# A change to a kernel

A Trainium2 kernel in raw Bass. Each change is traced through the code before it is run; then its result is given, and at the end why.

## The inputs

From the reference program:

~~~python
D_MODEL = 1024
BATCH = 1
SEQ = 1024
DEPTH = 2
DEC_BATCH = 1
DEC_SEQ = 64
PAST_LEN = 128
CHUNK = 64
PLE_DIM = 256
ALPHA = (2 * DEPTH) ** 0.25
BETA = (8 * DEPTH) ** -0.25
NORM_EPS = 1e-5
A_WIDTH = D_MODEL // 2
A_BLOCKS = 8
A_BLOCK_DIM = A_WIDTH // A_BLOCKS
A_CONV = 4
A_C = 8.0
B_HEADS = 4
B_HEAD_DIM = 128
B_WIDTH = B_HEADS * B_HEAD_DIM
B_CONV = 4
C_HEAD_DIM = 64
C_WIDTH = D_MODEL // 2
C_HEADS = C_WIDTH // C_HEAD_DIM
C_DECAY_LORA = 64
C_AAA_LORA = 64
C_GATE_LORA = 128
C_LNX_EPS = 64e-5
C_PROJ = 3 * C_WIDTH + C_DECAY_LORA + C_AAA_LORA + C_GATE_LORA
D_HEADS = 4
D_Q_LORA = 384
D_KV_LORA = 256
D_NOPE = 128
D_ROPE = 64
D_V = 128
D_WIDTH = D_HEADS * D_V
D_PROJ = D_Q_LORA + D_KV_LORA + D_ROPE
MLA_SCALE = (D_NOPE + D_ROPE) ** -0.5
ROPE_THETA = 10000.0
Q_BLOCK = 128
D_FF = 2816
FFN_CONV = 3
IN0 = 2 * A_WIDTH + 4 * B_WIDTH + 2 * B_HEADS
IN1 = C_PROJ + D_PROJ
kernel_name = 'hybrid_streaming_encoder_step'
~~~

The reference program's inputs, by name, type and shape:

~~~text
x_prompt: float32 [1, 1024, 1024]
x_sample: float32 [1, 64, 1024]
state_a_conv: float32 [1, 3, 512]
state_a_h: float32 [1, 512]
state_b_conv: float32 [1, 3, 1536]
state_b_s: float32 [1, 4, 128, 128]
state_c_shift: float32 [1, 1, 1792]
state_c_s: float32 [1, 8, 64, 64]
cache_d_ckv: float32 [1, 128, 256]
cache_d_krope: float32 [1, 128, 64]
state_ffn_conv: float32 [2, 1, 2, 5632]
p_prompt: float32 [2, 1, 1024, 256]
p_sample: float32 [2, 1, 64, 256]
w_in0: float32 [1024, 3080]
a_conv_w: float32 [4, 512]
a_conv_b: float32 [512]
a_w_r: float32 [8, 64, 64]
a_b_r: float32 [512]
a_w_i: float32 [8, 64, 64]
a_b_i: float32 [512]
a_lambda: float32 [512]
b_conv_w: float32 [4, 1536]
b_a_log: float32 [4]
b_dt_bias: float32 [4]
b_norm_g: float32 [128]
w_out0: float32 [1024, 1024]
w_in1: float32 [1024, 2496]
c_mu: float32 [1792]
c_w0: float32 [512]
c_w2: float32 [64, 512]
c_a0: float32 [512]
c_a2: float32 [64, 512]
c_g2: float32 [128, 512]
c_k_k: float32 [512]
c_k_a: float32 [512]
c_r_k: float32 [8, 64]
c_lnx_g: float32 [512]
c_lnx_b: float32 [512]
d_qa_g: float32 [384]
d_w_qb: float32 [384, 768]
d_kva_g: float32 [256]
d_w_kvb: float32 [256, 1024]
w_out1: float32 [1024, 1024]
ln_mix_g: float32 [2, 1024]
ln_mix_b: float32 [2, 1024]
ffn_w_up: float32 [2, 1024, 5632]
ffn_conv_w: float32 [2, 3, 5632]
ffn_conv_b: float32 [2, 5632]
ffn_w_down: float32 [2, 2816, 1024]
ln_ffn_g: float32 [2, 1024]
ln_ffn_b: float32 [2, 1024]
ple_w_gate: float32 [2, 1024, 1024]
ple_b_gate: float32 [2, 1024]
ple_w_proj: float32 [2, 256, 1024]
~~~

## The kernel

This version passes the check below. Parts that the changes do not touch are left out, as marked.

~~~python
def _np():
    import numpy as np
    return np
def column_plan():
    names = [("a_conv_w0", 4), ("a_conv_w1", 4), ("a_conv_w2", 4), ("a_conv_w3", 4)]
    plan, at = {}, 0
    for name, n in [("conv0_w0", 16), ("conv0_w1", 16), ("conv0_w2", 16), ("conv0_w3", 16), ("conv0_b", 16),
                    ("a_b_r", 4), ("a_b_i", 4), ("a_lambda", 4), ("b_norm_g", 1), ("c_mu", 14), ("c_w0", 4), ("c_a0", 4),
                    ("c_k_k", 4), ("c_k_a", 4), ("c_r_k", 4), ("c_lnx_g", 4), ("c_lnx_b", 4), ("d_qa_g", 3), ("d_kva_g", 2)]:
        plan[name] = at
        at += n
    for layer in range(2):
# ... lines 13 to 18 left out
    plan, at = {}, 0
# ... lines 20 to 27 left out
    plan, at = {}, 0
# ... lines 29 to 32 left out
S0, P0, NT = 4, 72, 1096
def lay_out(inp):
# ... lines 35 to 74 left out
    w1 = a["w_in1"]
# ... lines 76 to 91 left out
    def col(v):
        return np.asarray(v).reshape(-1, 128).T
    cp, ncol = column_plan()
    columns = np.zeros((128, ncol), f32)
# ... lines 96 to 113 left out
    sp, nsmall = small_plan()
# ... lines 115 to 145 left out
    inv = (f32(10000.0) ** (-np.arange(32, dtype=f32) / f32(32))).astype(f32)
# ... lines 147 to 167 left out
def gather(r):
    np = _np()
    op, _ = out_plan()
    def rows(v, at, n):
        return np.ascontiguousarray(v[:, :, at:at + n].transpose(2, 1, 0).reshape(1, n, -1))
# ... lines 173 to 178 left out
    for at in (3, 0):
        out.append(rows(conv[:, 0:4], at, 3))
    for at in (1, 0):
        out.append(rows(h, at, 1)[0])
    for at in (3, 0):
# ... lines 184 to 186 left out
    for at in (1, 0):
# ... lines 188 to 193 left out
    for at in (2, 0):
        out.append(np.stack([rows(f[:, i * 44:(i + 1) * 44], at, 2) for i in range(2)]))
    return tuple(out)
def build(nc, io, NU):
# ... lines 198 to 203 left out
    NB, BW = 4, NT // 4
    TILE = NT * 4
    cp, NCOL = column_plan()
# ... lines 207 to 212 left out
    with ctx:
        def sb(name, shape, dt=F32):
            return ctx.enter_context(nc.sbuf_tensor(name, shape, dt))
        def sem(name):
            return ctx.enter_context(nc.semaphore(name))
# ... lines 218 to 220 left out
        COL = sb("COL", [128, NCOL])
        SMALL = sb("SMALL", [128, NSMALL])
        KEPT = sb("KEPT", [128, NKEPT])
        EPS = sb("EPS", [128, 4])
# ... lines 225 to 228 left out
        KOC = [sb("KOC%d" % p, [128, 4]) for p in range(2)]
        base = -(-nc.sbuf_base // 32) * 32
        SLAB = (nc.sbuf_usable_end - base) // 32 * 32
        PS = ctx.enter_context(nc.psum_tensor("PS", [128, 8, 512], F32))
        def at(name, shape, offset, dt=F32):
            assert offset % 32 == 0
            n = 4
            for x in shape[1:]:
                n *= x
            assert offset + n <= SLAB, (name, offset + n, SLAB)
            return nc.alloc_sbuf_tensor_at(name, shape, dt, offset=base + offset)
        XH = at("XH", [128, 8, NT], 0, F32R)
        XL = at("XL", [128, 8, NT], 8 * TILE, F32R)
        AR = 16 * TILE
# ... lines 243 to 293 left out
        place = [AR]
        def room(name, shape, dt=F32):
            t, n = at(name, shape, place[0], dt), 4
            for x in shape[1:]:
                n *= x
            place[0] += -(-n // 32) * 32
            return t
# ... lines 301 to 320 stand in the diff
        def col(name, j=0):
            return COL[:, cp[name] + j:cp[name] + j + 1]
        def col_at(name, j):
            return COL[:, ds(cp[name] + j, 1)]
        BETA = BETA36[:, :].rearrange("p (c h) -> p c h", h=4)
        PSBA = PS[:, 7, 0:72].rearrange("p (c j) -> p c j", j=8)
        def col4(name):
            return COL[:, cp[name]:cp[name] + 4]
# ... lines 329 to 334 stand in the diff
        hi_split, unit_split = sem("hi_split"), sem("unit_split")
        unit_done, part_done = sem("unit_done"), sem("part_done")
        slot_act, slot_dve = sem("slot_act"), sem("slot_dve")
# ... lines 338 to 368 left out
        swapped, kr_done, kr_out, qkv_read = sem("swapped"), sem("kr_done"), sem("kr_out"), sem("qkv_read")
        q_rotated, v_done, v_read = sem("q_rotated"), sem("v_done"), sem("v_read")
        a_scores, a_max, a_probs, a_turned, a_keys, a_keys2 = [sem("a_" + x) for x in (
# ... lines 372 to 377 stand in the diff
            "c_in", "c_pe", "c_act", "c_dve", "c_pool")]
        x_hi, x_lo, x_out, y_out = sem("x_hi"), sem("x_lo"), sem("x_out"), sem("y_out")
        OUT_UNIT, OUT_PART = (24, 108 + 26), (0, 72 + 5)
# ... lines 381 to 384 left out
        class Stages:
            def __init__(self, *names):
                self.index = {n: k + 1 for k, n in enumerate(names)}
                self.count = len(names)
            def at(self, i, name):
                return i * self.count + self.index[name] + 1
            def before(self, i):
                return i * self.count + 1
# ... lines 393 to 406 left out
        class Steps:
# ... lines 408 to 417 left out
            def leave(self, count):
                assert self.n - self.start == self.per, (self.n - self.start, self.per)
                self.n, self.i = self.start + self.per * count, None
        def banks(slot, width=BW):
            return PS[:, 4 * slot:4 * slot + 4, 0:width]
# ... lines 423 to 446 stand in the diff
            return isinstance(j[0], int) and j == C_SAMPLE
        def starts_set(j):
            return isinstance(j[0], int) and j == (0, 0)
# ... lines 450 to 453 left out
        def chunk_columns(j, p):
            if is_sample(j):
                return slice(S0, S0 + 64)
            first = P0 + 64 * p + 128 * j[1]
            return slice(first, first + 64) if isinstance(j[0], int) else ds(128 * j[0] + first, 64)
        def run_chunks(eng, do):
# ... lines 460 to 468 left out
            with eng.Fori(1, 8) as i:
                together(FIRST, (i, 0), 0, SECOND, (i, -1), 1)
                together(FIRST, (i, 0), 1, SECOND, (i, 0), 0)
            together(FIRST, C_SAMPLE, 0, SECOND, (0, 7), 1)
            for x in SECOND:
                do(x, C_SAMPLE, 0)
# ... lines 475 to 482 stand in the diff
            return slice(64 * h, 64 * h + 64)
        PAIR_ID, PAIR_ONES = small("pair_identity", 64), small("pair_ones", 128)
        def flat(x):
            return x[:, :, :].rearrange("p m n -> p (m n)")
# ... lines 487 to 501 left out
        def matmul_unit(slot, ring, first, nk, hi, lo, width=BW):
# ... lines 503 to 513 left out
        def _(sp):
            sp.dma_start(COL[:, :], io["columns"]).then_inc(params_in, 16)
            sp.dma_start(SMALL[:, :], io["small"]).then_inc(params_in, 16)
            for k in range(8):
                sp.dma_start(X32[:, k, :], io["x"][:, k, :]).then_inc(x_in, 16)
            for s in range(2):
                sp.dma_start(RAW[:, s, :], io["units"][s]).then_inc(raw_in[s], 16)
            def load_units(first, last):
                with sp.Fori(first, last) as i:
                    for s in range(2):
                        sp.wait_ge(unit_split, 2 * i + s - 1)
# ... lines 525 to 544 stand in the diff
            sp.wait_ge(outs_done, 16)
        @block.gpsimd
        def _(pool):
            ZERO = EPS[:, 3:4]
            def zeros(h):
                return EPS[half(h), 3:4].unsqueeze(2).to_broadcast([64, 4, 64])
# ... lines 551 to 561 left out
            split_units(0, OUT_UNIT[1] // 2 + 1)
            def c_step(name, j, p):
                if name != "prep1":
# ... lines 565 to 571 stand in the diff
                    last = nc.gpsimd.tensor_tensor(A_B[p][half(h), :, half(h)], ARI[p][half(h), :, 0:64], zeros(h), ALU.add)
                last.then_inc(c_pool[p], 1)
                pool.wait_ge(c_dve[p], C_DVE.at(j, "bs"))
                for h in range(2):
                    last = nc.gpsimd.tensor_tensor(B_B[p][half(h), :, half(h)], B_S[p][half(h), :, :], zeros(h), ALU.add)
                last.then_inc(c_pool[p], 1)
# ... lines 578 to 581 left out
        def _(pe):
            pe.sem_inc(unit_done, 2)
            pe.wait_ge(xl_ready, 8)
            with pe.Fori(0, 12) as i:
                for s in range(2):
                    pe.wait_ge(unit_split, 2 * i + s + 1)
                    pe.wait_ge(slot_act, 2 * i + s + 1)
                    matmul_unit(s, s, 0, 8, XH, XL).then_inc(unit_done, 1)
# ... lines 590 to 716 left out
            def layer_end(l):
                first = OUT_UNIT[l]
# ... lines 719 to 861 left out
            def c_blocks(out, lhs, rhs, more=()):
                terms = [(lhs, rhs)] + list(more)
                for m in range(4):
                    for n, (l, r) in enumerate(terms):
                        last = nc.tensor.matmul(out[:, m, :], l[:, m, :], r if len(r.shape) == 2 else r[:, m, :],
                                                start=n == 0, stop=n == len(terms) - 1)
                return last
# ... lines 869 to 897 stand in the diff
                    pe.wait_ge(c_dve[p], C_DVE.at(j, "rs"))
                    for m in range(4):
                        last = nc.tensor.matmul(k_group(p)[:, m // 2, 192 * (m % 2):192 * (m % 2) + 192], K_B[p][:, m, :],
                                                ARI[p][:, m, :], start=True, stop=True)
                    last.then_inc(s, 1)
                    pe.wait_ge(c_pool[p], C_POOL.at(j, "b"))
# ... lines 904 to 907 left out
                elif name == "prep3":
                    pe.wait_ge(c_act[p], C_ACT.at(j, "kt"))
                    pe.wait_ge(c_dve[p], C_DVE.at(j, "rk"))
                    c_blocks(stacked(p, 1, 0), LM_B[p], PAIR_ID).then_inc(s, 1)
                    c_blocks(stacked(p, 2, 0), V_B[p], PAIR_ID).then_inc(s, 1)
                elif name[0] == "w":
                    pe.wait_ge(c_dve[p], C_DVE.at(j, "lm%d" % level))
                    c_blocks(stacked(p, 1, 0), LM_B[p], TT_S[p]).then_inc(s, 1)
# ... lines 916 to 922 left out
                elif name == "carry1":
# ... lines 924 to 926 left out
                    elif not is_first(j, p):
                        pe.wait_ge(c_dve[1 - p], C_DVE.at(other(j, p), "m"))
                    pe.wait_ge(c_act[p], C_ACT.at(j, "vt"))
                    c_blocks(stacked(p, 1, 0), A_B[p], state, [(AK_B[p], V_S[p])]).then_inc(s, 1)
                elif name == "carry2":
                    pe.wait_ge(c_act[p], C_ACT.at(j, "x"))
                    pe.wait_ge(c_dve[p], C_DVE.at(j, "tt5"))
                    c_blocks(stacked(p, 2, 0), TT_B[p], X_S[p]).then_inc(s, 1)
                elif name == "carry3":
                    pe.wait_ge(c_act[p], C_ACT.at(j, "u"))
                    c_blocks(stacked(p, 3, 0), BT_B[p], U_S[p], [(KT_B[p], V_S[p])]).then_inc(s, 1)
                    if is_sample(j):
                        pe.wait_ge(c_state_set, 1)
                    elif not is_first(j, p):
                        pe.wait_ge(c_act[1 - p], C_ACT.at(other(j, p), "mb"))
# ... lines 942 to 956 stand in the diff
            step = Steps(act, act_step)
            def root(j):
                act.wait_ge(norm_sum, j + 1)
# ... lines 960 to 967 left out
            for k in range(8):
                act.wait_ge(x_in, 128)
                nc.scalar.activation(XH[:, k, :], X32[:, k, :], ACT.Copy).then_inc(xh_ready, 1)
# ... lines 971 to 981 left out
            with act.Fori(0, 8) as i:
                for s in range(2):
# ... lines 984 to 986 left out
                    nc.scalar.activation(rows(XCQ[:, ds(2 * i + s, 1), :].rearrange("p a n -> p (a n)")), banks(s),
                                         ACT.Identity, scale=col_at("conv0_w3", 2 * i + s),
                                         bias=col_at("conv0_b", 2 * i + s)).then_inc(slot_act, 1)
# ... lines 990 to 1048 left out
            def prepare(i, p, n=128):
# ... lines 1050 to 1062 left out
                for h in range(4):
                    last = nc.scalar.activation(KO[p][:, h, :], PS[:, b + 3, 128 * h:128 * h + 128], ACT.Copy,
                                                scale=KOC[p][:, h:h + 1])
# ... lines 1066 to 1121 left out
            def norm(n, gain, bias):
# ... lines 1123 to 1136 left out
            def chunk(l, g, unit, first=False):
                for t in range(4):
# ... lines 1139 to 1144 left out
                    nc.scalar.activation(rows(CB[:, t, :]), banks(t % 2), ACT.Identity, scale=col_at("ffn_w2%d" % l, f),
                                         bias=col_at("ffn_b%d" % l, f)).then_inc(up_read, 1)
# ... lines 1147 to 1154 left out
            def layer_end(l):
                first, part = OUT_UNIT[l], OUT_PART[l]
# ... lines 1157 to 1218 left out
            for slot in range(2):
                act.wait_ge(m_sum, 3 + 2 * slot)
                nc.scalar.activation(rows(RSD[slot][:, :]), banks(slot), ACT.Sqrt, bias=EPS[:, 1:2],
                                     scale=1 / 384 if slot == 0 else 1 / 256).then_inc(m_root, 1)
# ... lines 1223 to 1268 left out
            def scaled(i, hh, n):
# ... lines 1270 to 1274 left out
                nc.scalar.activation(OB[0:nq, g, :], PS[0:nq, 6, 0:128], ACT.Copy, scale=AST[g][0:nq, 2:3]).then_inc(a_scaled, 1)
                act.wait_ge(a_back, s + 1)
                nc.scalar.activation(XH[:, ds(2 * i + hh + 4, 1), t0:t0 + own].rearrange("p a n -> p (a n)"), PS[:, 7, 0:own],
                                     ACT.Copy).then_inc(a_hi, 1)
            order = [(hh, n) for hh in range(2) for n in range(STEPS)]
            with act.Fori(0, 2) as i:
# ... lines 1281 to 1286 left out
                for x, (hh, n) in enumerate(order):
                    if x + 1 < len(order):
                        probs(i, *order[x + 1])
                    keys(i, hh, n)
                    scaled(i, hh, n)
# ... lines 1292 to 1321 stand in the diff
                    for h in range(2):
                        last = nc.scalar.activation(BT_B[p][half(h), :, half(h)], per_head(4 * p + 3)[half(h), :, 64:128],
                                                    ACT.Copy, scale=-1.0)
                    last.then_inc(s, 1)
                    act.wait_ge(c_dve[p], C_DVE.at(j, "rk"))
# ... lines 1327 to 1331 left out
                elif name == "prep3":
                    act.wait_ge(c_pe[p], C_PE.at(j, "vt"))
                    nc.scalar.activation(V_S[p][:, :, :], stacked(p, 2, 0), ACT.Copy).then_inc(s, 1)
# ... lines 1335 to 1337 left out
                elif name[0] == "w":
                    act.wait_ge(c_pe[p], C_PE.at(j, "lw%d" % level))
                    nc.scalar.activation(W_S[p][:, :, :], stacked(p, 1, 0), ACT.Copy).then_inc(s, 1)
# ... lines 1341 to 1344 left out
                elif name == "carry1":
                    act.wait_ge(c_pe[p], C_PE.at(j, "x"))
                    nc.scalar.activation(X_S[p][:, :, :], stacked(p, 1, 0), ACT.Copy).then_inc(s, 1)
                elif name == "carry2":
                    act.wait_ge(c_pe[p], C_PE.at(j, "u"))
                    nc.scalar.activation(U_S[p][:, :, :], stacked(p, 2, 0), ACT.Copy).then_inc(s, 1)
                elif name == "carry3":
                    if is_sample(j):
                        act.wait_ge(c_state_in, 16)
                        act.wait_ge(c_pe[1], C_PE.at((0, 7), "o"))
                        for h in range(2):
# ... lines 1356 to 1390 stand in the diff
            act.dma_start(io["y"], Y[:, :, :]).then_inc(y_out, 16)
            act.wait_ge(y_out, 16)
            act.wait_ge(kr_out, 16)
        @block.vector
        def _(dve):
            step = Steps(dve, dve_step)
            dve.sem_inc(conv_done, 2)
            for n, e in enumerate((1e-5, 1e-6, 64e-5, 0.0)):
                nc.vector.memset(EPS[:, n:n + 1], e).then_inc(eps_set, 1)
            for k in range(8):
                dve.wait_ge(xh_ready, k + 1)
                nc.vector.tensor_tensor(XL[:, k, :], X32[:, k, :], XH[:, k, :], ALU.subtract).then_inc(xl_ready, 1)
            dve.wait_ge(params_in, 32)
            step(nc.vector.tensor_copy(WBAH[:, :], small("w_beta_alpha", 64)))
            nc.vector.tensor_tensor(WBAL[:, :], small("w_beta_alpha", 64), WBAH[:, :], ALU.subtract).then_inc(ba_split, 1)
# ... lines 1406 to 1553 left out
            def norm(n):
# ... lines 1555 to 1562 left out
                def lo(k):
# ... lines 1564 to 1610 left out
            def layer_end(l):
                first = OUT_UNIT[l]
# ... lines 1613 to 1726 left out
            def low_out(i, hh, n):
# ... lines 1728 to 1731 left out
                nc.vector.tensor_tensor(XL[:, m, t0:t0 + own].rearrange("p a n -> p (a n)"), PS[:, 7, 0:own],
                                        XH[:, m, t0:t0 + own].rearrange("p a n -> p (a n)"), ALU.subtract).then_inc(a_hi, 1)
# ... lines 1734 to 1743 left out
            def level_blocks(l, p):
                for h in range(2):
                    mask = SMALL[half(h), sp_["level"] + 128 * l + 64 * h:sp_["level"] + 128 * l + 64 * h + 64]
                    last = nc.vector.tensor_tensor(LM_B[p][half(h), :, half(h)], stacked(p, 0, 0)[half(h), :, :],
                                                   pairs_of(mask), ALU.mult)
                return last
# ... lines 1750 to 1786 stand in the diff
                elif name == "prep2":
                    dve.wait_ge(c_pe[p], C_PE.at(j, "l"))
                    level_blocks(0, p).then_inc(s, 1)
                    dve.wait_ge(s, C_DVE.at(j, "lm0"))
                    nc.vector.tensor_tensor(TA_B[p][:, :, :], heads_of(IDENT), LM_B[p][:, :, :], ALU.subtract).then_inc(s, 1)
                    dve.wait_ge(c_pe[p], C_PE.at(j, "bg"))
# ... lines 1793 to 1816 left out
                elif name[0] == "t":
                    dve.wait_ge(c_pe[p], C_PE.at(j, "tt%d" % level))
                    nc.vector.tensor_tensor(TT_S[p][:, :, :], TT_S[p][:, :, :], stacked(p, 2, 0), ALU.subtract).then_inc(s, 1)
                    nc.vector.tensor_tensor(TA_B[p][:, :, :], TA_B[p][:, :, :], per_head(4 * p + 3), ALU.subtract).then_inc(s, 1)
                    level_blocks(level + 1, p).then_inc(s, 1)
                elif name == "carry2":
                    dve.wait_ge(c_act[p], C_ACT.at(j, "u"))
# ... lines 1824 to 1826 left out
                elif name == "carry3":
# ... lines 1828 to 1830 left out
                    dve.wait_ge(c_pe[p], C_PE.at(j, "m"))
                    if not is_first(j, p):
                        dve.wait_ge(c_act[1 - p], C_ACT.at(other(j, p), "mb"))
                    nc.vector.tensor_tensor(state[:, :, :], state[:, :, :], stacked(p, 3, 0), ALU.add).then_inc(s, 1)
# ... lines 1835 to 1856 stand in the diff
            step(nc.vector.memset(RUN[:, :], 1.0))
            nc.vector.memset(RUN[:, :].rearrange("p (c t) -> p c t", t=64)[:, :, 0:1], 0.0)
# ... lines 1859 to 1871 stand in the diff
def kernel(**inputs):
    import numpy as np
    import concourse.bacc as bacc
# ... lines 1875 to 1877 left out
    arrays, io = {}, {}
    for name, v in lay_out(inputs).items():
        arrays["in_" + name] = v
        io[name] = nc.dram_tensor("in_" + name, v.shape, mybir.dt.float32, kind="ExternalInput").ap()
    for name, shape in outputs().items():
        io[name] = nc.dram_tensor("out_" + name, shape, mybir.dt.float32, kind="ExternalOutput").ap()
# ... lines 1884 to 1886 left out
~~~

## The check

Each version is built for the chip and then run in the instruction-level simulator with its race detector on. The run must end, and the outputs must be finite and agree with the reference within bounds. A version can fail by a data race, a semaphore race, a deadlock, NaN or inf, wrong values, a read of memory that it has not written, or a refusal by the build. The simulator fills memory that was never written with NaN and refuses most reads of bytes that still belong to an earlier tile.

## Change 1, to the kernel above

~~~diff
--- before.py
+++ after.py
@@ -301,20 +301,27 @@
         def both(name, *shape):
             return [room("%s%d" % (name, p), [128, *shape]) for p in range(2)]
         LORA = room("LORA", [128, 2, 512])
+        WG = room("WG", [128, 2, NT])
+        RKV, PREP, BG, NORM = both("RKV", 3, NT), both("PREP", 4, NT), both("BG", 2, NT), both("NORM", NT)
+        K2R, SIGR, KKR, KKAR, BONUSR, GR = 0, 1, 2, 3, 0, 1
+        place[0] = AR
         RUN = room("RUN", [128, 256])
         MS = [room("MS%d" % n, [128, 4, 64]) for n in range(2)]
         MB = room("MB", [128, 4, 128])
-        CIN = both("CIN", 14, 64)
-        CUM, SA, CG, KKN, K2, BONUS, CT = [both(x, 4, 64) for x in ("CUM", "SA", "CG", "KKN", "K2", "BONUS", "CT")]
-        TW, SX = both("TW", 64), both("SX", 64)
+        CIN = both("CIN", 24, 64)
         A_B, B_B, K_B, V_B, LM_B, W_B, TA_B, AK_B, BT_B, KT_B, VT_B = [both(x, 4, 128) for x in (
             "A_B", "B_B", "K_B", "V_B", "LM_B", "W_B", "TA_B", "AK_B", "BT_B", "KT_B", "VT_B")]
         ARI = both("ARI", 4, 192)
         B_S, PI_S, TT_S, W_S, RB_S, RK_S, V_S = [both(x, 4, 64) for x in (
             "B_S", "PI_S", "TT_S", "W_S", "RB_S", "RK_S", "V_S")]
         PX = both("PX", 4, 65)
-        TT_B, U_B, X_S, U_S, CO = V_B, K_B, W_S, B_S, K2
+        TT_B, U_B, X_S, U_S = V_B, K_B, W_S, B_S
         ZEROED = [x[p] for x in (A_B, B_B, K_B, V_B, LM_B, W_B, AK_B, BT_B, KT_B, VT_B) for p in range(2)] + [MB]
+        TAIL = SLAB // 32 * 32
+        CO = at("CO", [128, 4, NT], TAIL - 4 * TILE)
+        assert place[0] <= TAIL - 4 * TILE, (place[0], TAIL - 4 * TILE)
+        place[0] = AR
+        BGL, SQC, INC = both("BGL", 2, NT), both("SQC", NT), both("INC", NT)
         def small(name, n, first=0):
             return SMALL[:, sp_[name] + first:sp_[name] + first + n]
         IDENT, ONES, UPPER = small("identity", 128), small("ones", 128), small("upper", 128)
@@ -329,6 +336,8 @@
         GATE = nc.dram_tensor("gate_rows", [4, 128, NT], F32).ap()
         XROW = nc.dram_tensor("x_rows", [128, 8, NT], F32).ap()
         CROW = nc.dram_tensor("c_rows", [14, 128, NT], F32).ap()
+        PROW = nc.dram_tensor("prepared_rows", [16, 128, NT], F32).ap()
+        BROW = nc.dram_tensor("bonus_gate_rows", [8, 128, NT], F32).ap()
         ZROW = nc.dram_tensor("z_rows", [4, 128, NT], F32).ap()
         params_in, x_in = sem("params_in"), sem("x_in")
         raw_in = [sem("raw_in0"), sem("raw_in1")]
@@ -372,6 +381,9 @@
             "scores", "max", "probs", "turned", "keys", "keys2")]
         a_out, a_inv, a_scaled, a_back, a_hi, q_staged = [sem("a_" + x) for x in (
             "out", "inv", "scaled", "back", "hi", "staged")]
+        e_wg, wg_ready, e_in, e_out = sem("e_wg"), sem("wg_ready"), [sem("e_in0"), sem("e_in1")], [sem("e_out0"), sem("e_out1")]
+        e_pe, e_act, e_dve, f_pe, f_act, f_dve = [sem(x) for x in ("e_pe", "e_act", "e_dve", "f_pe", "f_act", "f_dve")]
+        f_in = [sem("f_in0"), sem("f_in1")]
         c_ready, lora_in, c_state_in, c_state_set, c_state_out = [sem(x) for x in (
             "c_ready", "lora_in", "c_state_in", "c_state_set", "c_state_out")]
         c_in, c_pe, c_act, c_dve, c_pool = [[sem("%s%d" % (x, p)) for p in range(2)] for x in (
@@ -423,24 +435,28 @@
         def rows(x, width=BW):
             return x.rearrange("p (b n) -> p b n", n=width)
         C_LEVELS = range(1, 6)
-        FIRST = ["rows1", "rows2", "rows3", "rows4", "prep1", "prep2", "prep3", "w1", "t1", "w2", "t2"]
-        SECOND = ["w3", "t3", "w4", "t4", "w5", "t5", "carry1", "carry2", "carry3", "end1", "end2", "end3"]
+        FIRST = ["prep1", "prep2", "prep3", "w1", "t1", "w2", "t2", "w3"]
+        SECOND = ["t3", "w4", "t4", "w5", "t5", "carry1", "carry2", "carry3"]
         class ChunkStages:
             def __init__(self, *names):
                 self.index = {n: k + 1 for k, n in enumerate(names)}
                 self.count = len(names)
             def at(self, j, name):
                 return j[0] * self.count + (self.index[name] + self.count * j[1])
-        C_PE = ChunkStages("w", "a", "g", "norm", "bonus", "l", "kg", "bg", "mt", "vt",
-                           *[x + str(l) for l in C_LEVELS for x in (("lw", "ta", "tt") if l < 5 else ("lw", "tt"))], "x", "u", "m", "o",
-                           "mean", "var")
-        C_ACT = ChunkStages("tanh", "sx", "c", "a", "g", "square", "ln", "inv", "px", "pi", "bt", "kt", "vs", "vt",
-                            *[x + str(l) for l in C_LEVELS for x in ("ws", "wb")[:2 - (l == 5)]], "x", "u", "o", "mb",
-                            "square2", "ln2", "inv2", "affine", "hi")
-        C_DVE = ChunkStages("kk0", "scan", "k2a", "k2b", "k2", "kk", "b", "rk0", "rkk", "bonus", "as", "bs", "kb", "rs",
-                            "lm0", "ta0", "rb", "ak", "rk", "tt0", "lm1",
+        C_PE = ChunkStages("l", "kg", "bg", "mt", "vt",
+                           *[x + str(l) for l in C_LEVELS for x in (("lw", "ta", "tt") if l < 5 else ("lw", "tt"))],
+                           "x", "u", "m", "o")
+        C_ACT = ChunkStages("px", "pi", "bt", "kt", "vs", "vt",
+                            *[x + str(l) for l in C_LEVELS for x in ("ws", "wb")[:2 - (l == 5)]], "x", "u", "o", "mb")
+        C_DVE = ChunkStages("scan", "as", "bs", "kb", "rs", "lm0", "ta0", "rb", "ak", "rk", "tt0", "lm1",
                             *[x for l in C_LEVELS for x in ["tt%d" % l] + (["ta%d" % l, "lm%d" % (l + 1)] if l < 5 else [])],
-                            "u", "m0", "m", "centred", "scaled", "plus", "gated", "lo")
+                            "u", "m0", "m")
+        E_PE = Stages("w", "a", "g", "norm", "bonus")
+        E_ACT = Stages("w", "a", "g", "square", "ln", "inv")
+        E_DVE = Stages("kk0", "k2a", "k2", "kk", "b", "rkk", "bonus")
+        F_PE = Stages("mean", "var")
+        F_ACT = Stages("square", "ln", "inv", "affine", "hi")
+        F_DVE = Stages("centred", "scaled", "plus", "gated", "lo")
         C_POOL = ChunkStages("v", "a", "b")
         C_SAMPLE = (0, 8)
         def is_sample(j):
@@ -475,8 +491,6 @@
         DECAY = 0.6065306597126334
         def stacked(p, n, half):
             return PS[:, 4 * p + n, 256 * half:256 * half + 256].rearrange("p (m n) -> p m n", m=4)
-        def cols_of(name):
-            return COL[:, cp[name]:cp[name] + 4].unsqueeze(2).to_broadcast([128, 4, 64])
         def pairs_of(x, n=64):
             return x.unsqueeze(1).to_broadcast([x.shape[0], 4, n])
         def half(h):
@@ -525,20 +539,44 @@
                         sp.dma_start(RAW[:, s, :], io["units"][ds(2 * i + s, 1), :, :].rearrange("a p n -> p (a n)"))\
                           .then_inc(raw_in[s], 16)
             load_units(1, OUT_UNIT[1] // 2 + 2)
-            def load_chunk(j, p, columns):
-                sp.wait_ge(c_pool[p], C_POOL.at(j, "v"))
-                sp.wait_ge(c_dve[p], C_DVE.at(j, "rs"))
-                sp.dma_start(CIN[p][:, :, :], CROW[:, :, columns].rearrange("a p n -> p a n")).then_inc(c_in[p], 16)
             sp.wait_ge(a_hi, 73)
+            sp.dma_start(WG[:, :, :], CROW[12:14, :, :].rearrange("k p n -> p k n")).then_inc(e_wg, 16)
+            sp.dma_start(LORA[:, :, :], io["w_lora"]).then_inc(lora_in, 16)
+            def load_rows(m):
+                sp.dma_start(RKV[m % 2][:, :, :], CROW[0:12, :, :].rearrange("(k m) p n -> m p k n", m=4)[m])\
+                  .then_inc(e_in[m % 2], 16)
+            load_rows(0)
+            load_rows(1)
+            for m in range(4):
+                sp.wait_ge(e_dve, E_DVE.at(m, "bonus") - 1)
+                sp.wait_ge(e_act, E_ACT.at(m, "g") - 1)
+                sp.dma_start(PROW.rearrange("(k m) p n -> m p k n", m=4)[m], PREP[m % 2][:, :, :]).then_inc(e_out[m % 2], 16)
+                sp.dma_start(BROW.rearrange("(k m) p n -> m p k n", m=4)[m], BG[m % 2][:, :, :]).then_inc(e_out[m % 2], 16)
+                if m < 2:
+                    load_rows(m + 2)
             for p in range(2):
-                sp.dma_start(CIN[p][:, :, :], CROW[:, :, chunk_columns((0, 0), p)].rearrange("a p n -> p a n"))\
-                  .then_inc(c_in[p], 16)
-            sp.dma_start(LORA[:, :, :], io["w_lora"]).then_inc(lora_in, 16)
+                sp.wait_ge(e_out[p], 64)
+            def load_tokens(p, columns):
+                for first, rows_of in ((0, CROW[0:4]), (4, CROW[8:12]), (8, PROW)):
+                    n = rows_of.shape[0]
+                    sp.dma_start(CIN[p][:, first:first + n, :], rows_of[:, :, columns].rearrange("a p n -> p a n"))\
+                      .then_inc(c_in[p], 16)
             sp.dma_start(MS[1][:, :, :], io["s_c"]).then_inc(c_state_in, 16)
+            for p in range(2):
+                load_tokens(p, chunk_columns((0, 0), p))
             with sp.Fori(0, 7) as i:
                 for p in range(2):
-                    load_chunk((i, 0), p, chunk_columns((i, 1), p))
-            load_chunk((0, 7), 0, chunk_columns(C_SAMPLE, 0))
+                    sp.wait_ge(c_pool[p], C_POOL.at((i, 0), "v"))
+                    sp.wait_ge(c_dve[p], C_DVE.at((i, 0), "rs"))
+                    load_tokens(p, chunk_columns((i, 1), p))
+            sp.wait_ge(c_pool[0], C_POOL.at((0, 7), "v"))
+            sp.wait_ge(c_dve[0], C_DVE.at((0, 7), "rs"))
+            load_tokens(0, chunk_columns(C_SAMPLE, 0))
+            sp.wait_ge(c_act[0], C_ACT.at(C_SAMPLE, "mb"))
+            for m in range(4):
+                if m >= 2:
+                    sp.wait_ge(f_dve, F_DVE.at(m - 2, "gated") - 1)
+                sp.dma_start(BGL[m % 2][:, :, :], BROW.rearrange("(k m) p n -> m p k n", m=4)[m]).then_inc(f_in[m % 2], 16)
             load_units(OUT_UNIT[1] // 2 + 2, NU // 2)
             sp.wait_ge(kept_ready, 1)
             sp.dma_start(io["kept"], KEPT[:, :]).then_inc(outs_done, 16)
@@ -565,7 +603,7 @@
                     return
                 pool.wait_ge(c_act[p], C_ACT.at(j, "px"))
                 for h in range(2):
-                    last = nc.gpsimd.tensor_tensor(V_B[p][half(h), :, half(h)], CIN[p][half(h), 8:12, :], zeros(h), ALU.add)
+                    last = nc.gpsimd.tensor_tensor(V_B[p][half(h), :, half(h)], CIN[p][half(h), 4:8, :], zeros(h), ALU.add)
                 last.then_inc(c_pool[p], 1)
                 pool.wait_ge(c_dve[p], C_DVE.at(j, "as"))
                 for h in range(2):
@@ -869,29 +907,7 @@
             def c_step(name, j, p):
                 b, s = 4 * p, c_pe[p]
                 level = int(name[1:]) if name[0] in "wt" else 0
-                if name == "rows1":
-                    pe.wait_ge(c_act[p], C_ACT.at(j, "tanh"))
-                    for m in range(4):
-                        last = nc.tensor.matmul(stacked(p, 1, 0)[:, m, :], LORA[0:64, 0, 128 * m:128 * m + 128],
-                                                TW[p][0:64, :], start=True, stop=True)
-                    last.then_inc(s, 1)
-                    for m in range(4):
-                        last = nc.tensor.matmul(stacked(p, 2, 0)[:, m, :], LORA[64:128, 0, 128 * m:128 * m + 128],
-                                                CIN[p][64:128, 12, :], start=True, stop=True)
-                    last.then_inc(s, 1)
-                elif name == "rows2":
-                    pe.wait_ge(c_act[p], C_ACT.at(j, "sx"))
-                    for m in range(4):
-                        last = nc.tensor.matmul(stacked(p, 3, 0)[:, m, :], LORA[:, 1, 128 * m:128 * m + 128], SX[p][:, :],
-                                                start=True, stop=True)
-                    last.then_inc(s, 1)
-                elif name == "rows3":
-                    pe.wait_ge(c_act[p], C_ACT.at(j, "square"))
-                    nc.tensor.matmul(PS[:, b + 1, 0:256], PAIR_ONES, flat(CT[p]), start=True, stop=True).then_inc(s, 1)
-                elif name == "rows4":
-                    pe.wait_ge(c_dve[p], C_DVE.at(j, "rkk"))
-                    nc.tensor.matmul(PS[:, b + 2, 0:256], PAIR_ONES, flat(CT[p]), start=True, stop=True).then_inc(s, 1)
-                elif name == "prep2":
+                if name == "prep2":
                     pe.wait_ge(c_pool[p], C_POOL.at(j, "a"))
                     pe.wait_ge(c_dve[p], C_DVE.at(j, "bs"))
                     c_blocks(stacked(p, 0, 0), A_B[p], B_S[p]).then_inc(s, 1)
@@ -942,15 +958,44 @@
                     pe.wait_ge(c_dve[p], C_DVE.at(j, "u"))
                     c_blocks(stacked(p, 1, 0), MB, ARI[p][:, :, 64:128], [(U_B[p], RB_S[p]), (VT_B[p], RK_S[p])])\
                         .then_inc(s, 1)
-                elif name == "end1":
-                    pe.wait_ge(c_act[p], C_ACT.at(j, "o"))
-                    nc.tensor.matmul(PS[:, b, 0:256], PAIR_ONES, flat(CO[p]), start=True, stop=True).then_inc(s, 1)
-                elif name == "end2":
-                    pe.wait_ge(c_act[p], C_ACT.at(j, "square2"))
-                    nc.tensor.matmul(PS[:, b, 0:256], PAIR_ONES, flat(CT[p]), start=True, stop=True).then_inc(s, 1)
+            def e_product(m, use, lhs, rhs, partitions):
+                for n in range(NB):
+                    last = nc.tensor.matmul(PS[:, 4 * ((5 * m + use) % 2) + n, 0:BW], lhs, rhs[partitions, n * BW:(n + 1) * BW],
+                                            start=True, stop=True)
+                return last
+            whole = slice(0, 128)
+            pe.wait_ge(a_hi, 73)
             pe.wait_ge(lora_in, 16)
-            pe.wait_ge(a_hi, 73)
+            pe.wait_ge(wg_ready, 2)
+            for m in range(4):
+                if m:
+                    pe.wait_ge(e_act, E_ACT.at(m - 1, "ln") - 1)
+                e_product(m, 0, LORA[0:64, 0, 128 * m:128 * m + 128], WG[:, 0, :], half(0)).then_inc(e_pe, 1)
+                if m:
+                    pe.wait_ge(e_dve, E_DVE.at(m - 1, "bonus") - 1)
+                e_product(m, 1, LORA[64:128, 0, 128 * m:128 * m + 128], WG[:, 0, :], half(1)).then_inc(e_pe, 1)
+                pe.wait_ge(e_act, E_ACT.at(m, "w") - 1)
+                e_product(m, 2, LORA[:, 1, 128 * m:128 * m + 128], WG[:, 1, :], whole).then_inc(e_pe, 1)
+                pe.wait_ge(e_act, E_ACT.at(m, "square") - 1)
+                e_product(m, 3, PAIR_ONES, NORM[m % 2], whole).then_inc(e_pe, 1)
+                pe.wait_ge(e_dve, E_DVE.at(m, "rkk") - 1)
+                e_product(m, 4, PAIR_ONES, NORM[m % 2], whole).then_inc(e_pe, 1)
+            pe.wait_ge(e_dve, E_DVE.at(3, "bonus") - 1)
             run_chunks(pe, c_step)
+            pe.wait_ge(c_act[0], C_ACT.at(C_SAMPLE, "mb"))
+            for m in range(5):
+                if m < 4:
+                    if m:
+                        pe.wait_ge(f_dve, F_DVE.at(m - 1, "centred") - 1)
+                    for n in range(NB):
+                        last = nc.tensor.matmul(PS[:, n, 0:BW], PAIR_ONES, CO[:, m, n * BW:(n + 1) * BW], start=True, stop=True)
+                    last.then_inc(f_pe, 1)
+                if m:
+                    pe.wait_ge(f_act, F_ACT.at(m - 1, "square") - 1)
+                    for n in range(NB):
+                        last = nc.tensor.matmul(PS[:, 4 + n, 0:BW], PAIR_ONES, SQC[(m - 1) % 2][:, n * BW:(n + 1) * BW],
+                                                start=True, stop=True)
+                    last.then_inc(f_pe, 1)
             layer_end(1)
         @block.scalar
         def _(act):
@@ -1292,30 +1337,10 @@
             def c_step(name, j, p):
                 s = c_act[p]
                 level = int(name[1:]) if name[0] in "wt" else 0
-                if name == "rows1":
-                    act.wait_ge(c_in[p], 16 * j[0] + 16 + 16 * j[1])
-                    nc.scalar.activation(TW[p][0:64, :], CIN[p][0:64, 12, :], ACT.Tanh).then_inc(s, 1)
-                    nc.scalar.activation(SX[p][:, :], CIN[p][:, 13, :], ACT.Sigmoid).then_inc(s, 1)
-                elif name == "rows2":
-                    for kind, out, bias, bank in (("w", CUM, "c_w0", 1), ("a", SA, "c_a0", 2)):
-                        act.wait_ge(c_pe[p], C_PE.at(j, kind))
-                        for m in range(4):
-                            last = nc.scalar.activation(out[p][:, m, :], stacked(p, bank, 0)[:, m, :], ACT.Sigmoid,
-                                                        bias=col(bias, m))
-                        last.then_inc(s, 1)
-                    act.wait_ge(c_pe[p], C_PE.at(j, "g"))
-                    nc.scalar.activation(CG[p][:, :, :], stacked(p, 3, 0), ACT.Copy).then_inc(s, 1)
-                    act.wait_ge(c_dve[p], C_DVE.at(j, "kk0"))
-                    nc.scalar.activation(CT[p][:, :, :], KKN[p][:, :, :], ACT.Square).then_inc(s, 1)
-                elif name == "rows3":
-                    act.wait_ge(c_pe[p], C_PE.at(j, "norm"))
-                    nc.scalar.activation(CT[p][:, :, :], stacked(p, 1, 0), ACT.Ln, bias=EPS[:, 1:2]).then_inc(s, 1)
-                    act.wait_ge(s, C_ACT.at(j, "ln"))
-                    nc.scalar.activation(CT[p][:, :, :], CT[p][:, :, :], ACT.Exp, scale=-0.5).then_inc(s, 1)
-                elif name == "rows4":
+                if name == "prep1":
                     act.wait_ge(c_dve[p], C_DVE.at(j, "scan"))
-                    nc.scalar.activation(PX[p][:, :, 1:65], CUM[p][:, :, :], ACT.Exp, scale=-DECAY).then_inc(s, 1)
-                    nc.scalar.activation(PI_S[p][:, :, :], CUM[p][:, :, :], ACT.Exp, scale=DECAY).then_inc(s, 1)
+                    nc.scalar.activation(PX[p][:, :, 1:65], CIN[p][:, 12:16, :], ACT.Exp, scale=-DECAY).then_inc(s, 1)
+                    nc.scalar.activation(PI_S[p][:, :, :], CIN[p][:, 12:16, :], ACT.Exp, scale=DECAY).then_inc(s, 1)
                 elif name == "prep2":
                     act.wait_ge(c_pe[p], C_PE.at(j, "bg"))
                     act.wait_ge(c_dve[p], C_DVE.at(j, "rb"))
@@ -1356,35 +1381,54 @@
                             last = nc.scalar.activation(MB[half(h), :, half(h)], MS[1][half(h), :, :], ACT.Copy)
                         last.then_inc(c_state_set, 1)
                     act.wait_ge(c_pe[p], C_PE.at(j, "o"))
-                    nc.scalar.activation(CO[p][:, :, :], stacked(p, 1, 0), ACT.Copy).then_inc(s, 1)
+                    nc.scalar.activation(CO[:, :, chunk_columns(j, p)], stacked(p, 1, 0), ACT.Copy).then_inc(s, 1)
                     act.wait_ge(c_dve[p], C_DVE.at(j, "m"))
                     for h in range(2):
                         last = nc.scalar.activation(MB[half(h), :, half(h)], MS[is_sample(j)][half(h), :, :], ACT.Copy)
                     last.then_inc(s, 1)
-                elif name == "end1":
-                    act.wait_ge(c_dve[p], C_DVE.at(j, "centred"))
-                    nc.scalar.activation(CT[p][:, :, :], CO[p][:, :, :], ACT.Square).then_inc(s, 1)
-                elif name == "end2":
-                    act.wait_ge(c_pe[p], C_PE.at(j, "var"))
-                    nc.scalar.activation(CT[p][:, :, :], stacked(p, 0, 0), ACT.Ln, bias=EPS[:, 2:3], scale=1 / 64).then_inc(s, 1)
-                    act.wait_ge(s, C_ACT.at(j, "ln2"))
-                    nc.scalar.activation(CT[p][:, :, :], CT[p][:, :, :], ACT.Exp, scale=-0.5).then_inc(s, 1)
-                elif name == "end3":
-                    act.wait_ge(c_dve[p], C_DVE.at(j, "scaled"))
-                    for m in range(4):
-                        last = nc.scalar.activation(CO[p][:, m, :], CO[p][:, m, :], ACT.Identity, scale=col("c_lnx_g", m),
-                                                    bias=col("c_lnx_b", m))
-                    last.then_inc(s, 1)
-                    act.wait_ge(c_dve[p], C_DVE.at(j, "gated"))
-                    nc.scalar.activation(XH[:, 0:4, chunk_columns(j, p)], CO[p][:, :, :], ACT.Copy).then_inc(s, 1)
             act.wait_ge(a_hi, 73)
+            act.wait_ge(e_wg, 16)
+            nc.scalar.activation(WG[0:64, 0, :], WG[0:64, 0, :], ACT.Tanh).then_inc(wg_ready, 1)
+            nc.scalar.activation(WG[:, 1, :], WG[:, 1, :], ACT.Sigmoid).then_inc(wg_ready, 1)
+            for m in range(4):
+                p = m % 2
+                if m >= 2:
+                    act.wait_ge(e_out[p], 32)
+                act.wait_ge(e_pe, E_PE.at(m, "w") - 1)
+                nc.scalar.activation(rows(PREP[p][:, SIGR, :]), banks((5 * m) % 2), ACT.Sigmoid, bias=col("c_w0", m))\
+                  .then_inc(e_act, 1)
+                act.wait_ge(e_pe, E_PE.at(m, "a") - 1)
+                nc.scalar.activation(rows(PREP[p][:, KKAR, :]), banks((5 * m + 1) % 2), ACT.Sigmoid, bias=col("c_a0", m))\
+                  .then_inc(e_act, 1)
+                act.wait_ge(e_pe, E_PE.at(m, "g") - 1)
+                nc.scalar.activation(rows(BG[p][:, GR, :]), banks((5 * m + 2) % 2), ACT.Copy).then_inc(e_act, 1)
+                act.wait_ge(e_dve, E_DVE.at(m, "kk0") - 1)
+                nc.scalar.activation(NORM[p][:, :], PREP[p][:, KKR, :], ACT.Square).then_inc(e_act, 1)
+                act.wait_ge(e_pe, E_PE.at(m, "norm") - 1)
+                nc.scalar.activation(rows(NORM[p][:, :]), banks((5 * m + 3) % 2), ACT.Ln, bias=EPS[:, 1:2]).then_inc(e_act, 1)
+                act.wait_ge(e_act, E_ACT.at(m, "ln") - 1)
+                nc.scalar.activation(NORM[p][:, :], NORM[p][:, :], ACT.Exp, scale=-0.5).then_inc(e_act, 1)
             act.wait_ge(c_ready, 1)
             run_chunks(act, c_step)
+            def f_ln(m):
+                act.wait_ge(f_pe, F_PE.at(m, "var") - 1)
+                nc.scalar.activation(rows(INC[m % 2][:, :]), banks(1), ACT.Ln, bias=EPS[:, 2:3], scale=1 / 64).then_inc(f_act, 1)
+                act.wait_ge(f_act, F_ACT.at(m, "ln") - 1)
+                nc.scalar.activation(INC[m % 2][:, :], INC[m % 2][:, :], ACT.Exp, scale=-0.5).then_inc(f_act, 1)
+                act.wait_ge(f_dve, F_DVE.at(m, "scaled") - 1)
+                nc.scalar.activation(CO[:, m, :], CO[:, m, :], ACT.Identity, scale=col("c_lnx_g", m),
+                                     bias=col("c_lnx_b", m)).then_inc(f_act, 1)
+                act.wait_ge(f_dve, F_DVE.at(m, "gated") - 1)
+                nc.scalar.activation(XH[:, m, :], CO[:, m, :], ACT.Copy).then_inc(f_act, 1)
+            for m in range(4):
+                act.wait_ge(f_dve, F_DVE.at(m, "centred") - 1)
+                nc.scalar.activation(SQC[m % 2][:, :], CO[:, m, :], ACT.Square).then_inc(f_act, 1)
+                f_ln(m)
             for n, (out, p, j) in enumerate((("s_c_p", 1, (0, 7)), ("s_c_s", 0, C_SAMPLE))):
                 act.wait_ge(c_dve[p], C_DVE.at(j, "m"))
                 act.dma_start(io[out], MS[n][:, :, :]).then_inc(c_state_out, 16)
             act.wait_ge(c_state_out, 32)
-            act.wait_ge(c_dve[0], C_DVE.at(C_SAMPLE, "lo"))
+            act.wait_ge(f_dve, F_DVE.at(3, "lo") - 1)
             act.dma_start(XR[:, :, :], XROW).then_inc(x_back, 16)
             layer_end(1)
             act.wait_ge(gate_added, 20)
@@ -1750,37 +1794,16 @@
             def c_step(name, j, p):
                 s = c_dve[p]
                 level = int(name[1:]) if name[0] in "wt" else 0
-                r, k, v = [CIN[p][:, 4 * n:4 * n + 4, :] for n in range(3)]
-                if name == "rows2":
-                    if not starts_set(j):
-                        dve.wait_ge(s, C_DVE.at((j[0], j[1] - 1), "lo"))
-                    dve.wait_ge(c_in[p], 16 * j[0] + 16 + 16 * j[1])
-                    nc.vector.tensor_tensor(KKN[p][:, :, :], k, cols_of("c_k_k"), ALU.mult).then_inc(s, 1)
-                elif name == "rows3":
-                    dve.wait_ge(c_act[p], C_ACT.at(j, "c"))
-                    nc.vector.tensor_tensor_scan(flat(CUM[p]), RUN[:, :], flat(CUM[p]), 0.0, ALU.mult, ALU.add).then_inc(s, 1)
-                    dve.wait_ge(c_act[p], C_ACT.at(j, "a"))
-                    nc.vector.scalar_tensor_tensor(K2[p][:, :, :], SA[p][:, :, :], -1.0, k, ALU.add, ALU.mult).then_inc(s, 1)
-                    dve.wait_ge(s, C_DVE.at(j, "k2a"))
-                    nc.vector.tensor_tensor(K2[p][:, :, :], K2[p][:, :, :], cols_of("c_k_a"), ALU.mult).then_inc(s, 1)
-                    dve.wait_ge(s, C_DVE.at(j, "k2b"))
-                    nc.vector.tensor_tensor(K2[p][:, :, :], K2[p][:, :, :], k, ALU.add).then_inc(s, 1)
-                    dve.wait_ge(c_act[p], C_ACT.at(j, "inv"))
-                    nc.vector.tensor_tensor(KKN[p][:, :, :], KKN[p][:, :, :], CT[p][:, :, :], ALU.mult).then_inc(s, 1)
-                    dve.wait_ge(s, C_DVE.at(j, "kk"))
-                    nc.vector.tensor_tensor(SA[p][:, :, :], KKN[p][:, :, :], SA[p][:, :, :], ALU.mult).then_inc(s, 1)
-                    nc.vector.tensor_tensor(CT[p][:, :, :], r, K2[p][:, :, :], ALU.mult).then_inc(s, 1)
-                    dve.wait_ge(s, C_DVE.at(j, "rk0"))
-                    nc.vector.tensor_tensor(CT[p][:, :, :], CT[p][:, :, :], cols_of("c_r_k"), ALU.mult).then_inc(s, 1)
-                elif name == "rows4":
-                    dve.wait_ge(c_pe[p], C_PE.at(j, "bonus"))
-                    nc.vector.tensor_tensor(BONUS[p][:, :, :], stacked(p, 2, 0), v, ALU.mult).then_inc(s, 1)
-                elif name == "prep1":
+                r, k, kk, kka = [CIN[p][:, n:n + 4, :] for n in (0, 8, 16, 20)]
+                if name == "prep1":
+                    dve.wait_ge(c_in[p], 48 * j[0] + 48 + 48 * j[1])
+                    decay = CIN[p][:, 12:16, :].rearrange("p m n -> p (m n)")
+                    nc.vector.tensor_tensor_scan(decay, RUN[:, :], decay, 0.0, ALU.mult, ALU.add).then_inc(s, 1)
                     dve.wait_ge(c_act[p], C_ACT.at(j, "pi"))
-                    nc.vector.tensor_tensor(ARI[p][:, :, 0:64], KKN[p][:, :, :], PX[p][:, :, 0:64], ALU.mult).then_inc(s, 1)
-                    nc.vector.tensor_tensor(B_S[p][:, :, :], SA[p][:, :, :], PI_S[p][:, :, :], ALU.mult).then_inc(s, 1)
+                    nc.vector.tensor_tensor(ARI[p][:, :, 0:64], kk, PX[p][:, :, 0:64], ALU.mult).then_inc(s, 1)
+                    nc.vector.tensor_tensor(B_S[p][:, :, :], kka, PI_S[p][:, :, :], ALU.mult).then_inc(s, 1)
                     for h in range(2):
-                        last = nc.vector.tensor_tensor(K_B[p][half(h), :, half(h)], K2[p][half(h), :, :],
+                        last = nc.vector.tensor_tensor(K_B[p][half(h), :, half(h)], k[half(h), :, :],
                                                        PI_S[p][half(h), :, :], ALU.mult)
                     last.then_inc(s, 1)
                     nc.vector.tensor_tensor(ARI[p][:, :, 64:128], r, PX[p][:, :, 1:65], ALU.mult).then_inc(s, 1)
@@ -1835,22 +1858,28 @@
                     dve.wait_ge(s, C_DVE.at(j, "m0"))
                     nc.vector.tensor_tensor(state[:, :, :], state[:, :, :], PX[p][:, :, 64:65].to_broadcast([128, 4, 64]),
                                             ALU.mult).then_inc(s, 1)
-                elif name == "end1":
-                    dve.wait_ge(c_pe[p], C_PE.at(j, "mean"))
-                    nc.vector.scalar_tensor_tensor(CO[p][:, :, :], stacked(p, 0, 0), -1 / 64, CO[p][:, :, :],
-                                                   ALU.mult, ALU.add).then_inc(s, 1)
-                elif name == "end2":
-                    dve.wait_ge(c_act[p], C_ACT.at(j, "inv2"))
-                    nc.vector.tensor_tensor(CO[p][:, :, :], CO[p][:, :, :], CT[p][:, :, :], ALU.mult).then_inc(s, 1)
-                elif name == "end3":
-                    dve.wait_ge(c_act[p], C_ACT.at(j, "affine"))
-                    nc.vector.tensor_tensor(CO[p][:, :, :], CO[p][:, :, :], BONUS[p][:, :, :], ALU.add).then_inc(s, 1)
-                    dve.wait_ge(s, C_DVE.at(j, "plus"))
-                    nc.vector.tensor_tensor(CO[p][:, :, :], CO[p][:, :, :], CG[p][:, :, :], ALU.mult).then_inc(s, 1)
-                    dve.wait_ge(c_act[p], C_ACT.at(j, "hi"))
-                    where = chunk_columns(j, p)
-                    nc.vector.tensor_tensor(XL[:, 0:4, where], CO[p][:, :, :], XH[:, 0:4, where], ALU.subtract).then_inc(s, 1)
             dve.wait_ge(a_hi, 73)
+            for m in range(4):
+                p = m % 2
+                r, k, v = [RKV[p][:, n, :] for n in range(3)]
+                kk, k2, kka, x = PREP[p][:, KKR, :], PREP[p][:, K2R, :], PREP[p][:, KKAR, :], NORM[p][:, :]
+                dve.wait_ge(e_in[p], 16 * (m // 2) + 16)
+                if m >= 2:
+                    dve.wait_ge(e_out[p], 32)
+                nc.vector.tensor_scalar(kk, k, col("c_k_k", m), None, ALU.mult).then_inc(e_dve, 1)
+                dve.wait_ge(e_act, E_ACT.at(m, "a") - 1)
+                nc.vector.scalar_tensor_tensor(k2, kka, -1.0, k, ALU.add, ALU.mult).then_inc(e_dve, 1)
+                dve.wait_ge(e_dve, E_DVE.at(m, "k2a") - 1)
+                nc.vector.scalar_tensor_tensor(k2, k2, col("c_k_a", m), k, ALU.mult, ALU.add).then_inc(e_dve, 1)
+                dve.wait_ge(e_act, E_ACT.at(m, "inv") - 1)
+                nc.vector.tensor_tensor(kk, kk, x, ALU.mult).then_inc(e_dve, 1)
+                dve.wait_ge(e_dve, E_DVE.at(m, "kk") - 1)
+                nc.vector.tensor_tensor(kka, kk, kka, ALU.mult).then_inc(e_dve, 1)
+                nc.vector.scalar_tensor_tensor(x, r, col("c_r_k", m), k2, ALU.mult, ALU.mult).then_inc(e_dve, 1)
+                dve.wait_ge(e_pe, E_PE.at(m, "bonus") - 1)
+                nc.vector.tensor_tensor(rows(BG[p][:, BONUSR, :]), banks((5 * m + 4) % 2), rows(v), ALU.mult).then_inc(e_dve, 1)
+            for p in range(2):
+                dve.wait_ge(e_out[p], 64)
             for x in ZEROED:
                 nc.vector.memset(x[:, :, :], 0.0)
             step(nc.vector.memset(MS[0][:, :, :], 0.0))
@@ -1859,13 +1888,25 @@
             for p in range(2):
                 nc.vector.memset(PX[p][:, :, 0:1], 1.0)
                 nc.vector.tensor_copy(ARI[p][:, :, 128:192], pairs_of(PAIR_ID))
-            for x in (XH, XL):
-                nc.vector.memset(x[:, 0:4, 0:S0].bitcast(F32), 0.0)
-                nc.vector.memset(x[:, 0:4, S0 + 64:P0].bitcast(F32), 0.0)
+            nc.vector.memset(CO[:, :, 0:S0], 0.0)
+            nc.vector.memset(CO[:, :, S0 + 64:P0], 0.0)
             nc.vector.engine_nop().then_inc(c_ready, 1)
             dve.wait_ge(c_ready, 1)
             run_chunks(dve, c_step)
-            dve.wait_ge(c_dve[0], C_DVE.at(C_SAMPLE, "lo"))
+            for m in range(4):
+                o = CO[:, m, :]
+                dve.wait_ge(f_pe, (F_PE.at(m, "mean") if m == 0 else F_PE.at(m - 1, "var")) - (1 if m == 0 else 2))
+                nc.vector.scalar_tensor_tensor(rows(o), banks(0), -1 / 64, rows(o), ALU.mult, ALU.add).then_inc(f_dve, 1)
+                dve.wait_ge(f_act, F_ACT.at(m, "inv") - 1)
+                nc.vector.tensor_tensor(o, o, INC[m % 2][:, :], ALU.mult).then_inc(f_dve, 1)
+                dve.wait_ge(f_in[m % 2], 16 * (m // 2) + 16)
+                dve.wait_ge(f_act, F_ACT.at(m, "affine") - 1)
+                nc.vector.tensor_tensor(o, o, BGL[m % 2][:, BONUSR, :], ALU.add).then_inc(f_dve, 1)
+                dve.wait_ge(f_dve, F_DVE.at(m, "plus") - 1)
+                nc.vector.tensor_tensor(o, o, BGL[m % 2][:, GR, :], ALU.mult).then_inc(f_dve, 1)
+                dve.wait_ge(f_act, F_ACT.at(m, "hi") - 1)
+                nc.vector.tensor_tensor(XL[:, m, :], o, XH[:, m, :], ALU.subtract).then_inc(f_dve, 1)
+            dve.wait_ge(f_dve, F_DVE.at(3, "lo") - 1)
             dve.sem_inc(mix_ready[1], 4)
             layer_end(1)
             nc.vector.engine_nop().then_inc(kept_ready, 1)
~~~

### Trace

1. The diff, hunk by hunk.
 - Buffers: WG, RKV, PREP, BG and NORM start after LORA. `place[0] = AR` then restarts for RUN, MS, MB, the larger CIN and the block buffers. CO goes at the tail. A second restart at AR places BGL, SQC and INC.
 - DRAM: PROW [16,128,NT] and BROW [8,128,NT].
 - Semaphores: the e_* and f_* families.
 - Stage lists: rows1-4 and end1-3 leave the chunk loop, w3 moves to FIRST, and E_* and F_* are added.
 - Queues: SP loads rows, stores PROW/BROW and loads tokens and BGL. Pool reads v at CIN 4:8. PE, ACT and DVE gain a whole-row phase E before the chunks and a phase F after them. The zeroing of XH/XL pads becomes zeroing of CO pads.

2. Space. TILE is 4384 and AR is 70144.
 - Phase E: LORA 4096, WG 8768, RKV 26304, PREP 35072, BG 17536, NORM 8768. The sum is 100544, so it ends at 170688.
 - Chunk phase: RUN 1024, MS 2048, MB 2048, CIN 12288, eleven block pairs 45056, ARI 6144, seven pairs 14336, PX 2112. The sum is 85056, so it ends at 155200; CO adds 17536, giving 172736.
 - SLAB depends on left-out allocations. Against about 208 KiB there is no visible conflict.

3. Phase E banks: slot is `(5 * m + use) % 2`.
 - m=0: w 0, a 1, g 0, norm 1, bonus 0. m=1: w 1, a 0, g 1, norm 0, bonus 1.
 - w(1) on slot 1 follows `E_ACT.at(0, "ln") - 1` = 5, the last reader of norm(0). a(1) on slot 0 follows bonus(0) on DVE, count 7.
 - g reuses w's slot after `E_ACT.at(m, "w")`. norm follows square, which ACT issues after reading a. bonus follows rkk, which follows inv and thus the g copy.
 - PE order equals E_PE order, so `at - 1` counts are exact: 5m+1 to 5m+5.

4. Phase E data.
 - For m=2 ACT and DVE both wait `e_out[p] >= 32`, the two stores of m=0, before rewriting PREP[0] and BG[0]. `load_rows(2)` follows bonus(0), the last read of RKV[0].
 - Is rkk's k2 finished? The wait for "kk" (count 4) lies past "k2" (count 3), and closes it.
 - PROW order is K2R, SIGR, KKR, KKAR, giving CIN 8, 12, 16, 20. That matches `for n in (0, 8, 16, 20)` and the scan's 12:16. v, CROW 8:12, lands in CIN 4:8, as Pool reads it.

5. Handover into chunks. DVE zeroes after `e_out[p] >= 64` for both p, and SP loads MS[1] and the tokens after the same waits. Those stores follow bonus and g of every m, so LORA, WG and RKV have been read.

6. Chunk loop with the old "lo" wait gone. K_B is also U_B. Can DVE write K_B for j while PE still reads U_B for "o" of j-1? DVE writes it after `C_ACT.at(j, "pi")`; ACT's px and pi come after its CO copy of j-1, which waited for c_pe "o". Ordered. CIN counts are 48 per set from three loads, and the next set follows "v" and "rs". ACT's CIN reads precede "as", hence "rs".

7. Phase F on PE, counted by hand. f_pe is new and starts at 0; no added line pre-increments it.
 - m=0: mean(0), count 1.
 - m=1: mean(1), count 2; var(0), count 3.
 - m=2: mean(2), count 4; var(1), count 5.
 - m=3: mean(3), count 6; var(2), count 7.
 - m=4: var(3), count 8.
 So issue order is mean0, mean1, var0, mean2, var1, unlike the ("mean", "var") stage order.

8. What does ACT ask for? `act.wait_ge(f_pe, F_PE.at(m, "var") - 1)`, with `at` = i*count + index + 1. For m=0 this is 0*2+2+1-1 = 2. Count 2 is mean(1); var(0) is 3. For m=1 it is 4, which is mean(2), while var(1) is 5. For m=2 it is 6 against 7. For m=3 it is 8 and exact.

9. Does anything else order Ln(0) behind var(0)? mean(1) needs `centred` of 0, f_dve 1. var(0) needs `square` of 0, f_act 1. ACT issues square(0), waits for f_pe 2, then reads `banks(1)`, PS[:, 4:8]. var(0) writes PS[:, 4+n, 0:BW], the same banks. After mean(1) completes, both are free to start and neither waits for the other. mean(1) and square(0) start together after centred(0), so var(0) follows mean(1) directly as Ln wakes. The Trainium skill's PSUM page makes a TensorE write beside a ScalarE access in one bank and quadrant a collision, with wrong data read. This is a read-against-write race, on its first trip.

10. DVE's mean waits: m=0 asks 1, m=1 asks 2*0+3-2 = 1 while mean(1) is 2. This looks short too. Yet DVE's trip 1 comes after lo(0), which waited for hi(0), behind ACT's wait for f_pe 2. For m=2 it is behind f_pe 4, which is mean(2). These are covered through ACT.

11. MS. RUN covers AR+0..1024, and MS[0], MS[1] cover up to AR+3072. BGL[0] covers AR..AR+8768. SP loads BGL[0] after "mb" of the sample. ACT's `act.dma_start(io[out], MS[n][:, :, :])` now follows the F loop, whose `gated` waits imply f_in. So what the store reads is rows of BGL[0], not the states, on every schedule.

12. A hang? Phase F: mean0, centred0, square0, mean1, var0; every wait needs earlier work only, and the counts reached (8, 20, 20) meet all of them. SP's BGL trips for m=2 and 3 wait for gated(0) and gated(1).

13. Weighing. Two faults stand. The overwritten MS comes to light only at the state stores, after the F loop. The f_pe wait one short lets Ln read banks 4-7 with no order against the var matmuls for m=0, 1, 2, and the race detector meets that during the run, before those stores. Both increments come from PE in order, so the wait is not ambiguous; it names the wrong event. The forecast is a data race on PSUM.

Verdict before the run: it fails with a data race (chance of passing: 3 in 100).

### Result

The version failed with a data race.

~~~text
PsumBankConflict: PSUM bank conflict (core 0): Activation READ(PS) and the earlier PE WRITE(PS) both use PSUM bank 4, partitions 0-31, and nothing orders them: the earlier instruction is PE instruction #16475 and engine Activation is only synchronized with PE instructions through #16474.
Prior Instruction I-5641 :  PE Matmult wait:S[f_act]>=1 out=[dt.float32@PS_set+2048:[[4096, 128], [1, 274]]] in=[dt.float32@SQC0_200_set:[[1096, 128], [1, 274]], dt.float32@SMALL_set+256:[[2106, 128], [1, 128]]] start_tensor_calc=True stop_tensor_calc=True tile_size=(128, 128) tile_position=(0, 0) 
Current Instruction I-9440 : ACT Activation wait:S[f_pe]>=2 out=[dt.float32@INC0_202_set:[[1096, 128], [1, 1096]]] in=[dt.float32@PS_set+2048:[[4096, 128], [512, 4], [1, 274]], dt.float32@EPS_set+2:[[4, 128], [1, 1]], 0.015625, 0] func=ActivationFunctionType.Ln  update:S[f_act]++1
~~~

## Trying a fix

Steps 8 and 9 found it: ACT's `S[f_pe]>=2` covers PE #16474, mean(1), while #16475 starts var(0) in bank 4. The repair needs issue-order counts, 3, 5, 7, 8; DVE's mean counts likewise. It also cures step 11's MS overwrite and restores zero XH/XL pads, likely needed downstream.

~~~diff
--- before.py
+++ after.py
@@ -321,5 +321,5 @@
         CO = at("CO", [128, 4, NT], TAIL - 4 * TILE)
         assert place[0] <= TAIL - 4 * TILE, (place[0], TAIL - 4 * TILE)
-        place[0] = AR
+        place[0] = AR + 3072
         BGL, SQC, INC = both("BGL", 2, NT), both("SQC", NT), both("INC", NT)
         def small(name, n, first=0):
@@ -1412,5 +1412,5 @@
             run_chunks(act, c_step)
             def f_ln(m):
-                act.wait_ge(f_pe, F_PE.at(m, "var") - 1)
+                act.wait_ge(f_pe, (F_PE.at(m + 1, "mean") if m < 3 else F_PE.at(m, "var")) - 1)
                 nc.scalar.activation(rows(INC[m % 2][:, :]), banks(1), ACT.Ln, bias=EPS[:, 2:3], scale=1 / 64).then_inc(f_act, 1)
                 act.wait_ge(f_act, F_ACT.at(m, "ln") - 1)
@@ -1896,5 +1896,5 @@
             for m in range(4):
                 o = CO[:, m, :]
-                dve.wait_ge(f_pe, (F_PE.at(m, "mean") if m == 0 else F_PE.at(m - 1, "var")) - (1 if m == 0 else 2))
+                dve.wait_ge(f_pe, (F_PE.at(m, "mean") if m == 0 else F_PE.at(m - 1, "var")) - 1)
                 nc.vector.scalar_tensor_tensor(rows(o), banks(0), -1 / 64, rows(o), ALU.mult, ALU.add).then_inc(f_dve, 1)
                 dve.wait_ge(f_act, F_ACT.at(m, "inv") - 1)
@@ -1908,4 +1908,9 @@
                 nc.vector.tensor_tensor(XL[:, m, :], o, XH[:, m, :], ALU.subtract).then_inc(f_dve, 1)
             dve.wait_ge(f_dve, F_DVE.at(3, "lo") - 1)
+            for x in (XH, XL):
+                nc.vector.memset(x[:, 0:4, 0:S0].bitcast(F32), 0.0)
+                last = nc.vector.memset(x[:, 0:4, S0 + 64:P0].bitcast(F32), 0.0)
+            last.then_inc(f_dve, 1)
+            dve.wait_ge(f_dve, F_DVE.at(3, "lo"))
             dve.sem_inc(mix_ready[1], 4)
             layer_end(1)
~~~

ACT now waits for 3, 5, 7 and 8, and DVE for 1, 2, 4 and 6, exactly the products that each reads; every one of them needs earlier work only and none exceeds 8, so no hang is added. Buffers of phase F start at AR+3072, after RUN and both MS, and end at AR+38144, below CO. The pad memsets raise f_dve to 21, awaited before mix_ready. The remaining risk is an unseen alias or wrong values in parts that no run has yet reached. Chance of passing: 80 in 100.

The patched version passed the check.

The run confirms the patched waits; the patched version was not run on a chip. It cures the fault. The statement above that "The repair needs issue-order counts, 3, 5, 7, 8; DVE's mean counts likewise" is false for DVE: its short counts were covered through ACT, as step 10 found. That the pad zeros are "likely needed downstream" guesses at left-out lines, and no run tested that hunk or the MS move alone.

## Why change 1 failed

By the Trainium skill's PSUM page, a TensorE write and a ScalarE access in one bank and quadrant must be ordered. Before the change, "mean" came in `end1` and "var" in `end2`, so PE's issue order agreed with `C_PE`. On a chip the overlap raises a collision error and the read returns wrong data; Ln could also read before the variance exists.

The trace in hindsight. The forecast was right. Steps 7 to 9 decided it, and they hold. The layout totals of 100544 and 85056 bytes recount correctly.

Step 11's second fault, BGL[0] over MS before the state outputs leave, is real by the code, but the failing run stopped in phase F, before the state stores. The patched version lacks it: its phase F buffers start at AR+3072, after RUN and both MS. They do reuse MB, whose last reader, the sample's "o" product, precedes the "mb" that SP awaits.

Step 6 rests on the partly left-out `run_chunks`, and step 2 on an unseen SLAB. The failure came in phase F, so the build accepted the layout.

To carry over. When a producer loop is skewed so that one semaphore counts two kinds of product, write out the increments in issue order and compare each consumer's threshold with the count of the product it reads. When a new phase restarts allocation over old buffers, look for old data that is still to be stored.
